# A change to a kernel

A Trainium2 kernel in raw Bass. Each change is traced through the code before it is run; then its result is given, and at the end why.

## The inputs

From the reference program:

~~~python
D_MODEL = 2048
BATCH = 1
SEQ = 256
DEPTH = 1
SGU_WIDTH = D_MODEL // 2
SGU_CHUNK = 128
SGU_GROUPS = 8
SGU_GROUP_DIM = SGU_WIDTH // SGU_GROUPS
HY_WIDTH = D_MODEL // 2
HY_ORDER = 2
HY_SHORT = 3
HY_EMB = 33
HY_BANDS = (HY_EMB - 1) // 2
HY_FILTER_HIDDEN = 64
HY_DIRS = 2
HY_DECAY_TARGET = 1e-2
HY_FAST_DECAY = 0.3
HY_SLOW_DECAY = 1.5
HY_FILTER_INIT_SCALE = 0.05
N_BRANCHES = 2
D_FF = 4 * D_MODEL
IN_WIDTH = 2 * SGU_WIDTH + (HY_ORDER + 1) * HY_WIDTH + N_BRANCHES * D_MODEL
N_MOD = 6
DEEPNORM_ALPHA = (2.0 * DEPTH) ** 0.25
DEEPNORM_BETA = (8.0 * DEPTH) ** -0.25
LN_EPS = 1e-5
DEPTH_2 = 2
PLE_DIM = 256
POOL_EXPAND = 2
E_POOL = POOL_EXPAND * D_MODEL
POOL_WINDOWS = (2, 4, 8, 16)
N_POOL_GROUPS = len(POOL_WINDOWS)
G_POOL = E_POOL // N_POOL_GROUPS
N_HEADS = D_MODEL // 128
Q_RANK = 512
KV_RANK = 512
NOPE_DIM = 128
ROPE_DIM = 64
V_DIM = 128
QK_DIM = NOPE_DIM + ROPE_DIM
E_MLA = N_HEADS * V_DIM
ROPE_THETA = 10000.0
Q_BLOCK = 128
NEG_INF = -1e30
def setup_inputs(seed=0):
    out = dict(first_inputs(seed))
    for name, value in second_inputs(seed + 1).items():
        if name != "x":
            out[name + "_2"] = value
    return out
def setup_inputs(seed=0):
    import zlib
    import numpy as np
    out = dict(_drawn_inputs(seed))
    spreads = {}
    factors = {'b_ada': 4.589,
     'b_in': 8.0,
     'sgu_ln_g': 8.0,
     'sgu_ln_b': 8.0,
     'sgu_b': 8.0,
     'hy_conv_b': 8.0,
     'hy_w1': 5.372,
     'hy_b1': 8.0,
     'hy_w2': 4.528,
     'hy_b2': 8.0,
     'hy_freq': 8.0,
     'hy_w3': 4.513,
     'b_o': 4.278,
     'b_m1': 8.0,
     'b_m2': 3.976,
     'post_norm_2': 2.74,
     'pool_scale_2': 3.306,
     'mla_q_norm_2': 5.577,
     'mla_kv_norm_2': 3.804,
     'ple_norm_2': 23.172}
    for name, (base, spread) in spreads.items():
        noise = np.random.default_rng([zlib.crc32(name.encode()), seed]).standard_normal(out[name].shape)
        drawn = base * np.exp(spread * noise) if base else spread * noise
        out[name] = __import__('jax').numpy.asarray(drawn.astype(out[name].dtype))
    for name, factor in factors.items():
        out[name] = (out[name] * factor).astype(out[name].dtype)
    return out
~~~

## The kernel

This version passes the check below. Parts that the changes do not touch are left out, as marked.

~~~python
from contextlib import ExitStack
import math
import numpy as np
import concourse.bass as bass
from concourse import mybir
from concourse.alu_op_type import AluOpType as ALU
F32 = mybir.dt.float32
F32R = mybir.dt.float32r
I32 = mybir.dt.int32
ACT = mybir.ActivationFunctionType
AX = mybir.AxisListType
ds = bass.ds
P = 128
S = 256
D = 2048
KT = D // P
W1 = D // 2
FF = 4 * D
CH = 512
UNIT = 2048
HALF = UNIT // 2
SLOTS = 4
# ... lines 23 to 26 left out
NOPE, ROPE, VD = 128, 64, 128
# ... lines 28 to 30 left out
HID = 64
# ... lines 32 to 43 left out
    dft = np.stack([cos_tf, -sin_tf, (cos_tf / S).T, (-sin_tf / S).T])
# ... lines 45 to 53 left out
        for to in range(S):
# ... lines 55 to 57 left out
    freq = (10000.0 ** (-np.arange(0, ROPE, 2, dtype=np.float32) / ROPE))[None, :]
# ... lines 59 to 76 left out
        self.first, self.rounds, self.chunks = first, rounds, chunks
# ... lines 78 to 101 left out
    def half(self, i, j):
        return self._line(lambda r: 2 * self.kinds[:self.first + r * self.length + j].count("w"), i)
    def half_slot(self, j, half):
        return (2 * self.kinds[:self.first + j].count("w") + half) % SLOTS
# ... lines 106 to 108 left out
    for name, rounds, chunks in STREAM:
# ... lines 110 to 122 left out
def block_kernel(nc, a, out):
    ctx = ExitStack()
    ST = stages()
    def sem(name):
        return ctx.enter_context(nc.semaphore(name))
    ctx.enter_context(nc.sbuf_tensor("slab", [P, 207 * KB // 4], F32))
    def at(name, kb, shape, dt=F32):
        return nc.alloc_sbuf_tensor_at(name, [P, *shape], dt, offset=16512 + int(kb * KB))
    raw = [at(f"raw{i}", 8 * i, [UNIT]) for i in range(SLOTS)]
    w_hi = [at(f"w_hi{i}", 32 + 4 * i, [HALF], F32R) for i in range(SLOTS)]
    w_lo = [at(f"w_lo{i}", 48 + 4 * i, [HALF], F32R) for i in range(SLOTS)]
# ... lines 134 to 141 stand in the diff
    window = at("window", 140, [2, W1])
    w3 = at("w3", 148, [4 * W1])
# ... lines 144 to 151 left out
    spec_out = [at("spec_out0", 180, [4, CH]), at("spec_out1", 190, [4, CH])]
# ... lines 153 to 173 stand in the diff
    ln_b = at("ln_b", 160, [D])
# ... lines 175 to 212 left out
    y_fm = [at(f"y_fm{i}", 190 + 4 * i, [4, S]) for i in range(2)]
# ... lines 214 to 223 stand in the diff
    ones = at("ones", 204.125, [2])
# ... lines 225 to 233 left out
    freq = at("freq", 189, [ROPE // 2])
# ... lines 235 to 239 left out
    sm_max = at("sm_max", 206.75, [4, 2])
# ... lines 241 to 251 stand in the diff
    lo_split = sem("lo_split")
    first_done = sem("first_done")
    half_used = sem("half_used")
# ... lines 255 to 258 left out
    mod_ready = sem("mod_ready")
    pair_empty = sem("pair_empty")
    wide_empty = sem("wide_empty")
    fm_full = sem("fm_full")
    fm_empty = sem("fm_empty")
    fm_hi = sem("fm_hi")
    fm_lo = sem("fm_lo")
# ... lines 266 to 285 left out
    spec_stored = [sem(f"spec_stored{i}") for i in range(2)]
    bias_full = [sem(f"bias_full{i}") for i in range(2)]
# ... lines 288 to 293 left out
    std_ready = sem("std_ready")
# ... lines 295 to 311 stand in the diff
    hy_gated = sem("hy_gated")
    gate_sig = sem("gate_sig")
    gate_stored = [sem(f"gate_stored{i}") for i in range(2)]
    gate_loaded = [sem(f"gate_loaded{i}") for i in range(2)]
    mix_ready = sem("mix_ready")
# ... lines 317 to 359 left out
    o_ready = sem("o_ready")
# ... lines 361 to 367 stand in the diff
    IN_COLS = ([W1, W1 + CH, 0, CH] + [2 * W1 + W1 * part_n + CH * b for b in range(2) for part_n in range(3)] +
               [5 * W1 + CH * n for n in range(8)])
    def chunk_end(st, i, c):
        pattern = "".join(f + r for f, r in st.chunks[:c + 1])
        return st.half(i, pattern.rindex("w")) + 2
# ... lines 373 to 387 left out
    def _(sync):
        def load(st, i, j, src):
            slot = st.slot(j)
            kind = st.pattern[j]
# ... lines 392 to 399 left out
            dst = raw[slot][:, 0:size]
            if len(src.shape) == 3:
                dst = dst.rearrange("p (k n) -> p k n", k=src.shape[1])
            sync.dma_start(dst, src).then_inc(raw_full[slot], 16)
        def by_chunk(w, q, col, kts=4, width=CH):
# ... lines 405 to 408 left out
        def ada(n, block_n):
# ... lines 410 to 418 stand in the diff
        for i in range(8):
# ... lines 420 to 422 left out
        chunk = 0
        kk = 0
        for name in ("in_vu", "in_h", "in_h2", "in_g"):
            st = ST[name]
            for i in range(st.rounds):
                w = 0
                for j, kind in enumerate(st.pattern):
                    if kind == "a":
                        load(st, i, j, ada(kk % 16, 2 + kk // 16))
# ... lines 432 to 438 stand in the diff
        st = ST["mix"]
        w = b = 0
        for j, kind in enumerate(st.pattern):
# ... lines 442 to 448 left out
        def rows(st, w):
            rounds(sync, st, lambda i: [load(st, i, j, by_row(w, i * st.length + j)) for j in range(st.length)])
        st = ST["w_o"]
# ... lines 452 to 486 left out
        st = ST["pool_g"]
# ... lines 488 to 502 left out
        st = ST["mla_in"]
# ... lines 504 to 520 left out
    def _(pool):
        steps = [0]
        def then(ins):
            steps[0] += 1
            ins.then_inc(g_step, 1)
            pool.wait_ge(g_step, steps[0])
# ... lines 527 to 531 left out
        def start_acc(b):
            buf = acc[ADA_ACC[b]]
            nc.gpsimd.memset(buf[:], 0.0).then_inc(acc_zeroed, 1)
            pool.wait_ge(acc_zeroed, b + 1)
            col = ADA_COLS[b] * D
            pool.dma_start(buf[0:1, :], a["b_ada"][:, col:col + D]).then_inc(acc_ready[ADA_ACC[b]], 16)
# ... lines 538 to 540 left out
        for it in range(4):
# ... lines 542 to 545 left out
            nc.gpsimd.tensor_tensor(h_bwd[:], h_fwd[:], h_bwd[:], ALU.subtract).then_inc(filt_sum, 1)
        pool.wait_ge(spec_mm, 4)
        pool.dma_start(sgu_g[:], a["sgu_ln_g"][0].partition_broadcast(P)).then_inc(sgu_consts, 16)
# ... lines 549 to 626 stand in the diff
            for g in range(2):
# ... lines 628 to 633 stand in the diff
        pool.wait_ge(fm_full, 12)
        pool.wait_ge(mix_ready, 4)
        pool.dma_start(ln_g[:], a["ln1_g"][0].partition_broadcast(P)).then_inc(ln_consts, 16)
        pool.dma_start(ln_b[:], a["ln1_b"][0].partition_broadcast(P)).then_inc(ln_consts, 16)
        def pre_add(bias, gate, ready):
            then(nc.gpsimd.tensor_tensor(bias[:], bias[:], gate[:], ALU.mult))
            for t in range(2):
                then(nc.gpsimd.tensor_scalar(res[:, t], res[:, t], ALPHA, 1.0, ALU.mult, ALU.mult))
                nc.gpsimd.tensor_tensor(res[:, t], res[:, t], bias[:], ALU.add).then_inc(pre_ready, 1)
        pool.wait_ge(mod_ready, 4)
# ... lines 644 to 677 left out
        pool.wait_ge(fm_full, 67)
        pool.dma_start(post_g1[:], a["post_norm_2"][1].partition_broadcast(P)).then_inc(post_in[1], 16)
    @block.tensor
    def _(pe):
        mm = nc.tensor.matmul
        def products(st, i, j, half, kt, hi, lo, banks, first, last, tiles=(0, 1)):
            slot = st.half_slot(j, half)
            pe.wait_ge(lo_split, st.half(i, j) + half + 1)
            for c in range(2):
                wh, wl = (w[slot][:, c * CH:(c + 1) * CH] for w in (w_hi, w_lo))
                k = kt + c if isinstance(kt, int) else kt[0]
# ... lines 689 to 695 stand in the diff
            if 1 in tiles:
                ins.then_inc(half_used, 1)
            elif last and half == 1:
                ins.then_inc(first_done, 1)
        def pair(m):
# ... lines 701 to 707 stand in the diff
            kt = 0
            for kind in "".join(st.chunks[c]):
# ... lines 710 to 715 stand in the diff
            slot = g % 2 if slot is None else slot
            if not isinstance(g, int) or g >= 2:
                pe.wait_ge(fm_empty, g - 1)
            for k in range(4):
                for t in range(2):
                    ins = nc.tensor.transpose(fm_ps[slot][:, k, t * P:(t + 1) * P],
                                              src[:, t, (4 * q + k) * P:(4 * q + k + 1) * P], ident[:])
            ins.then_inc(fm_full, 1)
        def wide_products(st, s, hi, lo, kts, jit=False, kt0=0):
            def body(i):
                j = 0
                for c, kinds in enumerate(st.chunks):
# ... lines 728 to 734 left out
                    for q, tiles in ([(q, (0, 1)) for q in range(whole)] +
                                     [(q, (t,)) for t in range(2) for q in range(whole, len(loads))]):
                        kt = 4 * (c % 2) + q if jit else kt0 + 4 * n + q
# ... lines 738 to 747 left out
        def turn_heads(g, q):
# ... lines 749 to 753 left out
            ins.then_inc(fm_full, 1)
        def ada_sum(b, bank):
            pe.wait_ge(ada_added, 16 * (b + 1))
            for k in range(KT):
                ins = mm(ps[:, bank, k:k + 1], acc[ADA_ACC[b]][:, k * P:(k + 1) * P], ones[:, 0:1],
                         start=True, stop=True)
            ins.then_inc(ada_summed, 1)
# ... lines 761 to 766 stand in the diff
        mm(ps[0:HID, 0, 0:S], w1[0:EMB, :], feats[0:EMB, :], start=True, stop=True).then_inc(hid_mm, 1)
        pe.wait_ge(hid_sin, 1)
        mm(ps[0:HID, 0, 0:S], w2[0:HID, :], hid_arg[0:HID, :], start=True, stop=True).then_inc(hid_mm, 1)
# ... lines 770 to 776 left out
        for it in range(4):
# ... lines 778 to 780 left out
            for d in range(2):
                for t in range(2):
                    col = (2 * d + o) * W1 + c * CH
# ... lines 784 to 807 left out
        def first_chunk(st, groups, kts=KT):
            for g in range(4):
                pe.wait_ge(fm_lo, groups + g + 1)
# ... lines 811 to 814 left out
        st = ST["in_vu"]
        pe.wait_ge(mod_ready, 2)
        first_chunk(st, 0)
        chunk(st, 0, 1, 1, 1, x_hi, x_lo)
        chunk(st, 1, 0, 2, 2, x_hi, x_lo)
        chunk(st, 1, 1, 3, 3, x_hi, x_lo)
# ... lines 821 to 827 stand in the diff
                ins = mm(ps[:, 4 + 2 * t + g // 4, (g % 4) * P:(g % 4 + 1) * P], sgu_wT[:, g],
                         vu[:, 0, t, g * P:(g + 1) * P], start=True, stop=True)
# ... lines 830 to 881 stand in the diff
        pe.wait_ge(mix_ready, 4)
        turn(11, mixed[1], 0)
        pe.wait_ge(pair_empty, 26)
# ... lines 885 to 888 left out
        st = ST["w_o"]
        pe.wait_ge(mod_ready, 4)
        pe.wait_ge(fm_empty, 12)
# ... lines 892 to 897 left out
        st = ST["m1a"]
# ... lines 899 to 925 left out
        st = ST["pool_u"]
# ... lines 927 to 990 left out
        st = ST["mla_in"]
# ... lines 992 to 997 left out
        st = ST["k_pe"]
        pe.wait_ge(pair_empty, 71)
        for half in range(2):
# ... lines 1001 to 1012 left out
        for name, which, kts, m in (("w_uq", 0, 6, 73), ("w_ukv", 1, 8, 79)):
# ... lines 1014 to 1091 left out
    def _(act):
        steps = [0]
        def then(ins):
            steps[0] += 1
            ins.then_inc(s_step, 1)
            act.wait_ge(s_step, steps[0])
        def round_unit(st, i, j):
            for half in range(2):
                h = st.half(i, j) + half
                if half == 0:
                    act.wait_ge(raw_full[st.slot(j)], st.landed(i, j))
                if not isinstance(h, int) or h >= SLOTS:
                    act.wait_ge(half_used, h - (SLOTS - 1))
# ... lines 1105 to 1111 stand in the diff
            for c, (front, rest) in enumerate(st.chunks):
                for n, kind in enumerate(front + rest):
                    if n == len(front):
                        hook(i, c)
                    if kind == "w":
                        round_unit(st, i, j)
# ... lines 1118 to 1123 stand in the diff
            group_read(g, s, read)
            group_round(g, s, hi)
        def group_read(g, s, read):
            y = y_fm[s % 2]
# ... lines 1128 to 1134 stand in the diff
                for k in range(4):
                    ins = read(k, y[:, k], ps_g[:, k])
            ins.then_inc(fm_empty, 1)
        def group_round(g, s, hi):
            act.wait_ge(fm_empty, g + 1)
            nc.scalar.copy(hi, y_fm[s % 2][:]).then_inc(fm_hi, 1)
# ... lines 1141 to 1147 left out
        def rows(name):
            return a[name].rearrange("a (k p) -> (a k) p", p=P)
        vectors = [
            (ident[:], a["k_ident"]), (rows_a[0:64, :], rows("b_m1")), (rows_a[64:96, :], rows("pre_norm_2")),
            (rows_a[96:128, :], rows("ple_norm_2")), (pos_i[0:2, :], rows("positions_2")),
            (rows_b[0:32, :], rows("pool_scale_2")), (rows_b[32:36, :], rows("mla_q_norm_2")),
            (rows_b[36:40, :], rows("mla_kv_norm_2")), (rows_b[40:48, :], a["sgu_b"][0]),
# ... lines 1155 to 1160 stand in the diff
            (freq[:], a["k_freq"][0].partition_broadcast(P)), (w3[0:HID, :], a["hy_w3"][0]),
# ... lines 1162 to 1167 left out
        for dst, src in vectors:
            act.dma_start(dst, src).then_inc(vectors_in, 16)
        for n, (dst, src) in enumerate(matrices):
# ... lines 1171 to 1182 left out
        for it in range(4):
            act.wait_ge(spec_mm, it + 1)
            slot = 1 - it % 2
            if it >= 2:
                act.wait_ge(spec_stored[slot], 16)
            to = spec_out[slot][:].rearrange("p a n -> p (a n)")
# ... lines 1189 to 1191 left out
        def in_vu(i, c):
# ... lines 1193 to 1195 left out
            act.wait_ge(mod_ready, 2)
            act.wait_ge(spec_stored[1], 32)
            for q in range(4):
                group(q, q, x_hi[:, 4 * q:4 * q + 4, :], affine(mod[:, 1], mod[:, 0], q))
        def gelu(n):
            act.wait_ge(pair_empty, n + 1)
            part = vu[:, n // 2, :, (n % 2) * CH:(n % 2 + 1) * CH]
            nc.scalar.activation(part, part, ACT.Gelu).then_inc(gelu_done, 1)
# ... lines 1204 to 1233 stand in the diff
            act.wait_ge(gate_sig, n + 1)
            act.dma_start(gate_dram[:, n * CH:(n + 1) * CH].rearrange("(t p) n -> p t n", p=P), gate_out[n % 2][:]) \
                .then_inc(gate_stored[n % 2], 16)
        def in_g(i, c):
            n = 2 * i + c
# ... lines 1239 to 1259 stand in the diff
        run(ST["mix"], 0, mix_hook)
        st = ST["w_o"]
        run(st, 0, lambda i, c: [group(g, g, x_hi[:, 4 * (g - 8):4 * (g - 7), :], None) for g in (10, 11)]
# ... lines 1263 to 1271 left out
        def root_of_var(n):
            for t in range(2):
# ... lines 1274 to 1276 left out
                nc.scalar.activation(rstd[:, 0, t:t + 1], rstd[:, 0, t:t + 1], ACT.Sqrt, scale=1.0 / D,
                                     bias=eps[:, 1:2]).then_inc(std_ready, 1)
# ... lines 1279 to 1474 left out
    def _(dve):
        steps = [0]
        tt, tsc, stt = nc.vector.tensor_tensor, nc.vector.tensor_scalar, nc.vector.scalar_tensor_tensor
        def then(ins):
            steps[0] += 1
            ins.then_inc(v_step, 1)
            dve.wait_ge(v_step, steps[0])
# ... lines 1482 to 1498 left out
        def run(st, i, hook, ada=None, before=None):
            j = n_a = 0
            if before and isinstance(i, int) and i == 0:
                before()
            for c, (front, rest) in enumerate(st.chunks):
                for n, kind in enumerate(front + rest):
                    if n == len(front):
                        hook(i, c)
                    if kind == "w":
                        rest_unit(st, i, j)
                    else:
                        block_n, kk = ada(i, n_a)
                        add_ada(st, i, j, block_n, kk)
                        n_a += 1
                    j += 1
                if not rest:
                    hook(i, c)
        def no(i, c):
            pass
        def group_rest(s, hi, lo):
            dve.wait_ge(fm_hi, s + 1)
            tt(lo, y_fm[s % 2][:], hi.bitcast(F32), ALU.subtract).then_inc(fm_lo, 1)
        dve.wait_ge(vectors_in, 16 * N_VECTORS)
        nc.vector.tensor_copy(pos_f[0:2, :], pos_i[0:2, :]).then_inc(pos_ready, 1)
# ... lines 1523 to 1528 stand in the diff
        then(tt(cond[:], sig_c[:], fm_b[:, COL["c"]:COL["c"] + KT], ALU.mult))
        def sine_arg(buf, n, k):
            then(tsc(n, buf, INV_2PI, MAGIC, ALU.mult, ALU.add))
# ... lines 1532 to 1535 left out
        def hidden(layer):
            dve.wait_ge(hid_mm, layer + 1)
            bias = fm_b[0:HID, COL["b1"] + layer:COL["b1"] + layer + 1]
            freq = fm_b[0:HID, COL["freq"]:COL["freq"] + 1]
# ... lines 1540 to 1555 left out
        st = ST["ada"]
        for i in range(8):
# ... lines 1558 to 1563 left out
            if i == (1, 3, 4, 5)[3]:
                dve.wait_ge(ada_summed, 1)
# ... lines 1566 to 1571 stand in the diff
        def in_vu(i, c):
            if i or c:
# ... lines 1574 to 1576 left out
            tsc(mod[:, 1], ps[:, 1, 0:KT], 1.0, None, ALU.add).then_inc(mod_ready, 1)
            for q in range(4):
# ... lines 1579 to 1589 stand in the diff
            out_of_pair(ST["in_g"], n // 2, n % 2, 10 + n, gate_out[n % 2][:])
        st = ST["in_vu"]
# ... lines 1592 to 1603 left out
        def sgu_norm2():
# ... lines 1605 to 1607 left out
            for t in range(2):
# ... lines 1609 to 1611 left out
                tt(v, v, sgu_b[:], ALU.add).then_inc(vn_ready, 1)
        def in_h(i, c):
            n = 2 * i + c
# ... lines 1615 to 1621 stand in the diff
                sgu_norm2()
        st = ST["in_h"]
        for i in range(2):
            run(st, i, in_h, lambda i, n: (2, 8 + 4 * i + n))
        def sgu_gate():
            dve.wait_ge(gelu_done, 4)
            for t in range(2):
                dve.wait_ge(sgu_mm, t + 1)
                for g in range(8):
                    u = vu[:, 1, t, g * P:(g + 1) * P]
                    ins = stt(out=u, in0=ps[:, 4 + 2 * t + g // 4, (g % 4) * P:(g % 4 + 1) * P],
# ... lines 1633 to 1639 stand in the diff
        def multiply(n):
# ... lines 1641 to 1665 stand in the diff
                gate_out_(n - 1)
# ... lines 1667 to 1669 left out
                regate(n // 2 - 1)
# ... lines 1671 to 1676 stand in the diff
        st = ST["mix"]
        def mix_out(i, branch):
            n = i % 2
            dve.wait_ge(half_used, chunk_end(ST["mix"], 0, 2 * i + branch))
            banks = ps[:, 2 * branch:2 * branch + 2, :]
            if branch == 0:
                dve.wait_ge(gate_loaded[n], 32 * (i // 2 + 1))
                if i >= 2:
                    dve.wait_ge(fm_full, 8 + i - 1)
                tt(mixed[n][:], banks, gate_in[n][:, 0], ALU.mult).then_inc(pair_empty, 1)
            else:
                tt(mix_b[:], banks, gate_in[n][:, 1], ALU.mult).then_inc(pair_empty, 1)
                dve.wait_ge(pair_empty, 18 + 2 * i + 2)
                tt(mixed[n][:], mixed[n][:], mix_b[:], ALU.add).then_inc(mix_ready, 1)
        def mix_hook(_, n):
            i, c = n // 2, n % 2
# ... lines 1693 to 1701 stand in the diff
                mix_out(i - 1, 1)
                if i >= 2:
                    group_rest(8 + i - 2, x_hi[:, 4 * (i - 2):4 * (i - 1), :], x_lo[:, 4 * (i - 2):4 * (i - 1), :])
# ... lines 1705 to 1729 left out
        def copy_pair(st, i, c, slot, to, free=None):
# ... lines 1731 to 1736 left out
        st = ST["w_o"]
# ... lines 1738 to 2006 left out
~~~

## The check

Each version is built for the chip and then run in the instruction-level simulator with its race detector on. The run must end, and the outputs must be finite and agree with the reference within bounds. A version can fail by a data race, a semaphore race, a deadlock, NaN or inf, wrong values, a read of memory that it has not written, or a refusal by the build. The simulator fills memory that was never written with NaN and refuses most reads of bytes that still belong to an earlier tile. The race detector takes semaphore waits and drains, with what follows from them, as order. Queue order serves between TensorE's matmuls and transposes, except in the row-tile case below; on another engine it does not order a compute instruction's write after an earlier compute instruction's read, whatever the distance. It also counts as data races, when nothing orders them, two engines on one PSUM bank and 32-partition quadrant, reads included; two matmuls from different row tiles of one tiling mode into one bank and quadrant; and two Pool instructions in which different Q7 cores both read or both write the same 16 partitions, the cores being counted from each operand's start partition. A wait on an engine's compute instruction covers its earlier compute instructions. Most reads of SBUF or PSUM bytes last written under another tensor's name are refused, padding included.

## Change 1, to the kernel above

~~~diff
--- before.py
+++ after.py
@@ -134,8 +134,8 @@
     res = at("res", 64, [2, D])
     x_hi = at("x_hi", 80, [KT, S], F32R)
     x_lo = at("x_lo", 96, [KT, S], F32R)
-    ya_hi = at("ya_hi", 64, [W1 // P, S], F32R)
-    ya_lo = at("ya_lo", 72, [W1 // P, S], F32R)
+    ya_hi = at("ya_hi", 148, [W1 // P, S], F32R)
+    ya_lo = at("ya_lo", 156, [W1 // P, S], F32R)
     acc = [at("ada_acc0", 112, [D]), at("ada_acc1", 120, [D])]
     dft = at("dft", 128, [4, 2, S])
     sgu_wT = at("sgu_wT", 136, [8, P])
@@ -153,21 +153,16 @@
     vu = at("vu", 140, [2, 2, W1])
     sgu_g = at("sgu_g", 156, [W1])
     sgu_b = at("sgu_b", 160, [W1])
-    zh_out = [at(f"zh_out{i}", 164 + 4 * i, [2, CH]) for i in range(2)]
-    shift = [at(f"shift{i}", 64 + 8 * i, [2, 2, CH]) for i in range(2)]
-    conv_w = at("conv_w", 172, [4, CH])
+    z_fm = [at(f"z_fm{i}", 176 + 4 * i, [4, S]) for i in range(2)]
+    hy = [at(f"hy{i}", 64 + 100 * i, [3, 4, S]) for i in range(2)]
+    hy_r = [at(f"hy_r{i}", 64 + 100 * i, [3, 4, S], F32R) for i in range(2)]
+    hy_tm = at("hy_tm", 76, [2, CH])
     spec = at("spec", 136, [4, CH])
-    prod = at("prod", 144, [4, CH])
-    part = at("part", 152, [2, CH])
-    hy_v = [at(f"hy_v{i}", 156 + 12 * i, [2, CH]) for i in range(2)]
-    hy_x = [at(f"hy_x{i}", 160 + 4 * i, [2, CH]) for i in range(2)]
-    yb_hi = at("yb_hi", 172, [W1 // P, S], F32R)
-    yb_lo = at("yb_lo", 180, [W1 // P, S], F32R)
-    gate_out = [at(f"gate_out{i}", 180 + 4 * i, [2, CH]) for i in range(2)]
-    skip = at("skip", 188, [CH])
-    gate_in = [at(f"gate_in{i}", 136 + 8 * i, [2, 2, CH]) for i in range(2)]
-    mixed = [at(f"mixed{i}", 152 + 4 * i, [2, CH]) for i in range(2)]
-    mix_b = at("mix_b", 160, [2, CH])
+    prod_re = at("prod_re", 144, [2, CH])
+    gate_out = [at("gate_out0", 184, [2, CH]), at("gate_out1", 176, [2, CH])]
+    gate_in = [at("gate_in0", 136, [2, 2, CH]), at("gate_in1", 180, [2, 2, CH])]
+    mixed = [at("mixed0", 144, [2, CH]), at("mixed1", 164, [2, CH])]
+    mix_b = at("mix_b", 76, [2, CH])
     normed = at("normed", 136, [2, D])
     bias_o = at("bias_o", 128, [D])
     ln_g = at("ln_g", 152, [D])
@@ -214,10 +209,12 @@
     sgu_raw = at("sgu_raw", 190, [8, P])
     rows_a = at("rows_a", 194, [P])
     rows_b = at("rows_b", 194.5, [P])
+    rows_c = at("rows_c", 195, [P])
     bias_bc = [at(f"bias_bc{i}", 198 + 2 * i, [CH]) for i in range(2)]
     ident = at("ident", 202, [P])
     fm_a = at("fm_a", 202.5, [P])
     fm_b = at("fm_b", 203, [P])
+    fm_c = at("fm_c", 189.5, [120])
     mod = at("mod", 203.5, [6, KT])
     cond = at("cond", 204, [KT])
     sig_c = at("sig_c", 204.0625, [KT])
@@ -241,11 +238,11 @@
     sm_sum = at("sm_sum", 206.78125, [4, 2])
     sm_inv = at("sm_inv", 206.8125, [4, 2])
     ss = at("ss", 206.84375, [2, 2])
-    COL = dict(pool_scale=0, q_norm=32, kv_norm=36, sgu_b=40, c=48, ln1_g=64, ln1_b=80, b1=96, b2=97, freq=98)
+    COL = dict(pool_scale=0, q_norm=32, kv_norm=36, sgu_b=40, c=48, ln1_g=64, ln1_b=80, b1=96, b2=97, freq=98, skip=100)
+    CONV = dict(z=0, w=24, b=96)
     ps = ctx.enter_context(nc.psum_tensor("ps", [P, 8, CH], F32))
     fm_ps = [ps[:, 4 + 2 * g:6 + 2 * g, :].rearrange("p a (b s) -> p (a b) s", s=S) for g in range(2)]
     spec_dram = nc.dram_tensor("spec_dram", [2, 2, P, 4 * CH], F32).ap()
-    conv_dram = nc.dram_tensor("conv_dram", [6, P, 2 * CH], F32).ap()
     gate_dram = nc.dram_tensor("gate_dram", [S, 2 * D], F32).ap()
     raw_full = [sem(f"raw_full{i}") for i in range(SLOTS)]
     hi_split = sem("hi_split")
@@ -295,17 +292,11 @@
     vn_ready = sem("vn_ready")
     sgu_mm = sem("sgu_mm")
     sgu_out = sem("sgu_out")
-    shifted = [sem(f"shifted{i}") for i in range(2)]
-    edges_set = sem("edges_set")
-    row_set = sem("row_set")
-    conv_read = sem("conv_read")
+    z_fm_ready = sem("z_fm_ready")
     conv_done = sem("conv_done")
-    conv_w_in = sem("conv_w_in")
-    conv_stored = sem("conv_stored")
-    hy_v_in = sem("hy_v_in")
-    hy_x_in = [sem(f"hy_x_in{i}") for i in range(2)]
+    tm_full = sem("tm_full")
+    tm_ready = sem("tm_ready")
     spec_in = sem("spec_in")
-    skip_in = sem("skip_in")
     hy_f = sem("hy_f")
     hy_prod = sem("hy_prod")
     hy_i = sem("hy_i")
@@ -361,7 +352,7 @@
     out_stored = sem("out_stored")
     RES_END = 10
     block = ctx.enter_context(nc.Block())
-    N_VECTORS = 15
+    N_VECTORS = 19
     ADA_COLS = [0, 1, 3, 2, 4, 5]
     ADA_ACC = [0, 1, 1, 0, 1, 0]
     ADA_NTH = [1, 1, 2, 2, 3, 3]
@@ -410,9 +401,9 @@
             col = ADA_COLS[block_n] * D
             return w_ada[:, ds(n, 1), col:col + D]
         def load_bias(n, col):
-            slot = n % 2 if isinstance(n, int) else None
+            slot = n % 2
             if n >= 2:
-                sync.wait_ge(pair_empty, n - 1)
+                sync.wait_ge(pair_empty, min(n - 1, 3) if n <= 11 else n - 1)
             sync.dma_start(bias_bc[slot][:], a["b_in"][0, col:col + CH].partition_broadcast(P)) \
                 .then_inc(bias_full[slot], 16)
         st = ST["ada"]
@@ -432,7 +423,7 @@
                         kk += 1
                         continue
                     load(st, i, j, by_chunk(w_in, w % 4, IN_COLS[chunk]))
-                    if w % 4 == 2:
+                    if w % 4 == 2 and name in ("in_vu", "in_g"):
                         load_bias(chunk, IN_COLS[chunk])
                     w += 1
                     chunk += w % 4 == 0
@@ -549,78 +540,30 @@
         pool.dma_start(sgu_b[:], a["sgu_ln_b"][0].partition_broadcast(P)).then_inc(sgu_consts, 16)
         pool.wait_ge(mod_ready, 2)
         start_acc(2)
-        def load_conv_w(n):
-            col = IN_COLS[4 + n] - 2 * W1
-            pool.dma_start(conv_w[:, 0:3], a["hy_conv_w"][0, :, col:col + CH].partition_broadcast(P)) \
-                .then_inc(conv_w_in, 16)
-            pool.dma_start(conv_w[:, 3], a["hy_conv_b"][0, col:col + CH].partition_broadcast(P)) \
-                .then_inc(conv_w_in, 16)
-        def load_block(n, dst, done):
-            pool.dma_start(dst.rearrange("p t n -> p (t n)"), conv_dram[n]).then_inc(done, 16)
+        start_acc(3)
         def load_spec(n):
             b, o = n // 2, n % 2
-            for slot in range(2 if n == 0 else 0):
-                pool.wait_ge(spec_stored[slot], 32)
             pool.dma_start(spec[:].rearrange("p a n -> p (a n)"), spec_dram[o, b]).then_inc(spec_in, 16)
-        def load_skip(n):
-            b, o = n // 2, n % 2
-            pool.dma_start(skip[:], a["hy_skip"][0, o, b * CH:(b + 1) * CH].partition_broadcast(P)) \
-                .then_inc(skip_in, 16)
-        pool.wait_ge(fm_full, 4)
-        for i in range(2):
-            nc.gpsimd.memset(shift[i][96:P, 1, 1], 0.0).then_inc(edges_set, 1)
-        load_conv_w(0)
-        for n in range(6):
-            if n == 1:
-                start_acc(3)
-            if n == 3:
-                pool.wait_ge(vn_ready, 2)
-                pool.wait_ge(conv_stored, 32)
-                load_block(0, hy_v[0][:], hy_v_in)
-                load_block(1, hy_x[0][:], hy_x_in[0])
-            if n == 4:
-                pool.wait_ge(fm_full, 6)
-                load_spec(0)
-                load_skip(0)
-            pool.wait_ge(conv_w_in, 32 * (n + 1))
-            pool.wait_ge(shifted[n % 2], 64 * (n // 2 + 1))
-            now, before, after = zh_out[n % 2][:], shift[n % 2][:, 0], shift[n % 2][:, 1]
-            nc.gpsimd.memset(shift[n % 2][0:1, 0, 0], 0.0).then_inc(row_set, 1)
-            pool.wait_ge(row_set, n + 1)
-            w = [conv_w[:, j:j + 1, :].to_broadcast([P, 2, CH]) for j in range(4)]
-            nc.gpsimd.tensor_tensor(before, before, w[0], ALU.mult)
-            nc.gpsimd.tensor_tensor(after, after, w[2], ALU.mult)
-            then(nc.gpsimd.tensor_tensor(now, now, w[1], ALU.mult))
-            nc.gpsimd.tensor_tensor(before, before, now, ALU.add).then_inc(conv_read, 1)
-            pool.wait_ge(conv_read, n + 1)
-            then(nc.gpsimd.tensor_tensor(before, before, after, ALU.add))
-            nc.gpsimd.tensor_tensor(before, before, w[3], ALU.add).then_inc(conv_done, 1)
-            pool.wait_ge(conv_done, n + 1)
-            pool.dma_start(conv_dram[n].rearrange("p (t n) -> p t n", t=2), before).then_inc(conv_stored, 16)
-            if n < 5:
-                load_conv_w(n + 1)
-            if n == 4:
-                pool.wait_ge(conv_stored, 64)
-                load_block(2, hy_x[1][:], hy_x_in[1])
-        load_block(3, hy_v[1][:], hy_v_in)
+        for slot in range(2):
+            pool.wait_ge(spec_stored[slot], 32)
+        pool.wait_ge(fm_full, 6)
+        load_spec(0)
         pool.wait_ge(mod_ready, 3)
         start_acc(4)
-        for n in range(1, 4):
-            pool.wait_ge(hy_prod, n)
-            load_spec(n)
-            pool.wait_ge(hy_gated, n)
-            load_skip(n)
-            if n == 1:
-                pool.wait_ge(conv_stored, 96)
-                load_block(4, hy_x[0][:], hy_x_in[0])
-            if n == 2:
-                load_block(5, hy_x[1][:], hy_x_in[1])
+        pool.wait_ge(hy_i, 1)
+        load_spec(1)
+        pool.wait_ge(fm_full, 7)
+        load_spec(2)
+        pool.wait_ge(hy_i, 2)
+        load_spec(3)
         for i in range(4):
             if i >= 2:
                 pool.wait_ge(mix_ready, i - 1)
             if i < 2:
-                pool.wait_ge(hy_prod if i == 0 else hy_gated, 4)
+                pool.wait_ge(fm_full, 8)
                 pool.wait_ge(gate_stored[i], 48)
+                if i:
+                    pool.wait_ge(gate_stored[0], 64)
             if i == 2:
                 for g in range(2):
                     pool.wait_ge(gate_stored[g], 64)
@@ -628,6 +571,7 @@
                 pool.dma_start(gate_in[i % 2][:, g],
                                gate_dram[:, g * D + i * CH:g * D + (i + 1) * CH].rearrange("(t p) n -> p t n", p=P)) \
                     .then_inc(gate_loaded[i % 2], 16)
+        pool.wait_ge(hy_gated, 4)
         pool.dma_start(bias_o[:], a["b_o"][0].partition_broadcast(P)).then_inc(bias_o_in, 16)
         pool.wait_ge(half_used, end(ST["mix"]))
         pool.dma_start(res[:], a["x"][0].rearrange("(t p) n -> p t n", p=P)).then_inc(x_again, 16)
@@ -689,7 +633,8 @@
                 start, stop = (first and c == 0, last and c == 1) if isinstance(kt, int) else (first, last)
                 for t in tiles:
                     bank = banks(c, t)
-                    xh, xl = (x[:, k, t * P:(t + 1) * P] for x in (hi, lo))
+                    xh, xl = (x(k)[:, t * P:(t + 1) * P] if callable(x) else x[:, k, t * P:(t + 1) * P]
+                              for x in (hi, lo))
                     mm(bank, xh, wl, start=start, stop=False)
                     mm(bank, xh, wh, start=False, stop=False)
                     ins = mm(bank, xl, wh, start=False, stop=stop)
@@ -701,7 +646,7 @@
             return lambda c, t: ps[:, 2 * m + t, :]
         def wide(half):
             return lambda c, t: ps[:, 4 * t + 2 * half + c, :]
-        def chunk(st, i, c, m, m_static, hi, lo, kts=KT):
+        def chunk(st, i, c, m, m_static, hi, lo, kts=KT, middle=None):
             j = sum(len(f + r) for f, r in st.chunks[:c])
             if not isinstance(m, int) or m >= 2:
                 pe.wait_ge(pair_empty, m - 1)
@@ -710,6 +655,30 @@
                 if kind == "w":
                     for half in range(2):
                         products(st, i, j, half, kt, hi, lo, pair(m_static % 2), kt == 0, kt + 2 == kts)
+                        kt += 2
+                    if middle and kt == KT // 2:
+                        middle()
+                j += 1
+        def chunk_fm(st, i, c, m):
+            j = sum(len(f + r) for f, r in st.chunks[:c])
+            pe.wait_ge(pair_empty, m - 1)
+            kt = 0
+            for kind in "".join(st.chunks[c]):
+                if kind == "w":
+                    for half in range(2):
+                        slot = st.half_slot(j, half)
+                        pe.wait_ge(lo_split, st.half(i, j) + half + 1)
+                        for e in range(2):
+                            k = kt + e
+                            for ct in range(4):
+                                wh, wl = (w[slot][:, e * CH + ct * P:e * CH + (ct + 1) * P] for w in (w_hi, w_lo))
+                                to = ps[:, 2 * (m % 2) + ct // 2, ct % 2 * S:(ct % 2 + 1) * S]
+                                mm(to, wl, x_hi[:, k, :], start=k == 0 and ct % 2 == 0, stop=False,
+                                   skip_group_check=True)
+                                mm(to, wh, x_hi[:, k, :], start=False, stop=False, skip_group_check=True)
+                                ins = mm(to, wh, x_lo[:, k, :], start=False, stop=k == KT - 1,
+                                         skip_group_check=True)
+                        ins.then_inc(half_used, 1)
                         kt += 2
                 j += 1
         def turn(g, src, q, slot=None):
@@ -761,6 +730,7 @@
         pe.wait_ge(vectors_in, 16 * N_VECTORS)
         nc.tensor.transpose(ps[:, 4, 0:P], rows_a[:], ident[:])
         nc.tensor.transpose(ps[:, 4, P:2 * P], rows_b[:], ident[:])
+        nc.tensor.transpose(ps[:, 4, 3 * P:3 * P + 120], rows_c[0:120, :], ident[0:120, 0:120])
         pe.wait_ge(pos_ready, 1)
         nc.tensor.transpose(ps[:, 4, 2 * P:2 * P + 2], pos_f[0:2, :], ident[0:2, 0:2]).then_inc(setup_tr, 1)
         pe.wait_ge(hidden_in, 64)
@@ -821,7 +791,7 @@
         st = ST["in_h"]
         for i in range(2):
             for c in range(2):
-                chunk(st, i, c, 4 + 2 * i + c, c, x_hi, x_lo)
+                chunk_fm(st, i, c, 4 + 2 * i + c)
         pe.wait_ge(vn_ready, 2)
         for t in range(2):
             for g in range(8):
@@ -830,52 +800,62 @@
             ins.then_inc(sgu_mm, 1)
         st = ST["in_h2"]
         for c in range(2):
-            chunk(st, 0, c, 8 + c, c, x_hi, x_lo)
+            chunk_fm(st, 0, c, 8 + c)
         pe.wait_ge(sgu_out, 1)
         turn(4, vu[:, 1], 0)
         turn(5, vu[:, 1], 1)
         pe.wait_ge(fm_empty, 5)
         ada_sum(2, 4)
-        def forward(n):
+        def turn_signal(n):
             b, o = n // 2, n % 2
             if n == 0:
-                pe.wait_ge(mod_ready, 3)
                 pe.wait_ge(fm_empty, 6)
+            if o == 0:
+                pe.wait_ge(conv_done, 3 * b + 1)
             else:
                 pe.wait_ge(hy_gated, n)
-            if o == 0:
-                pe.wait_ge(hy_v_in, 16 * (b + 1))
+            for t in range(2):
+                for ct in range(4):
+                    ins = nc.tensor.transpose(ps[:, 6 + t, ct * P:(ct + 1) * P], hy[b][:, 0, ct, t * P:(t + 1) * P],
+                                              ident[:])
+            ins.then_inc(tm_full, 1)
+        def forward(n):
+            pe.wait_ge(tm_ready, n + 1)
+            if n == 0:
+                pe.wait_ge(mod_ready, 3)
+            else:
+                pe.wait_ge(hy_gated, n)
             for m in range(2):
                 for f in range(2):
                     for t in range(2):
-                        ins = mm(ps[:, 4 + 2 * m + f, :], dft[:, m, t, f * P:(f + 1) * P], hy_v[b][:, t, :],
+                        ins = mm(ps[:, 4 + 2 * m + f, :], dft[:, m, t, f * P:(f + 1) * P], hy_tm[:, t, :],
                                  start=t == 0, stop=t == 1)
             ins.then_inc(hy_f, 1)
         def inverse(n):
             pe.wait_ge(hy_prod, n + 1)
-            for t in range(2):
-                for m in range(2):
+            for ct in range(4):
+                for m, part in enumerate((prod_re[:], spec[:, 2:4])):
                     for f in range(2):
-                        ins = mm(ps[:, 4 + t, :], dft[:, 2 + m, f, t * P:(t + 1) * P], prod[:, 2 * m + f, :],
-                                 start=m + f == 0, stop=m + f == 2)
-            ins.then_inc(hy_i, 1)
+                        ins = mm(ps[:, 4 + ct // 2, ct % 2 * S:(ct % 2 + 1) * S], part[:, f, ct * P:(ct + 1) * P],
+                                 dft[:, 2 + m, f, :], start=m + f == 0, stop=m + f == 2)
+            ins.then_inc(fm_full if n % 2 else hy_i, 1)
         st = ST["in_g"]
         for n in range(8):
-            chunk(st, n // 2, n % 2, 10 + n, n, x_hi, x_lo)
+            chunk(st, n // 2, n % 2, 10 + n, n, x_hi, x_lo,
+                  middle=(lambda n=n: turn_signal(n // 2)) if n % 2 == 0 else None)
             if n % 2 == 0:
                 forward(n // 2)
             else:
                 inverse(n // 2)
-        turn(6, hy_v[0], 0, slot=1)
+        def yb(part):
+            return lambda k: hy_r[k // 4][:, part, k % 4, :]
         st = ST["mix"]
         pe.wait_ge(fm_lo, 6)
         for i in range(4):
             chunk(st, 0, 2 * i, i * 2 + 18, 0, ya_hi, ya_lo, W1 // P)
             if i == 0:
-                pe.wait_ge(hy_gated, 4)
-                turn(7, hy_v[1], 0, slot=0)
                 pe.wait_ge(fm_lo, 8)
-            chunk(st, 0, 2 * i + 1, i * 2 + 19, 1, yb_hi, yb_lo, W1 // P)
+            chunk(st, 0, 2 * i + 1, i * 2 + 19, 1, yb(1), yb(2), W1 // P)
             if i:
                 pe.wait_ge(mix_ready, i)
                 turn(8 + i - 1, mixed[(i - 1) % 2], 0)
@@ -1105,7 +1085,7 @@
                 n = st.size // 2
                 nc.scalar.copy(w_hi[st.half_slot(j, half)][:, 0:n], raw[st.slot(j)][:, half * n:(half + 1) * n]) \
                     .then_inc(hi_split, 1)
-        def run(st, i, hook, before=None):
+        def run(st, i, hook, before=None, tail=None):
             j = 0
             if before and isinstance(i, int) and i == 0:
                 before()
@@ -1118,6 +1098,8 @@
                     j += 1
                 if not rest:
                     hook(i, c)
+                if tail:
+                    tail(i, c)
         def no(i, c):
             pass
         def group(g, s, hi, read):
@@ -1128,7 +1110,7 @@
             act.wait_ge(fm_full, g + 1)
             if s >= 2:
                 act.wait_ge(fm_lo, s - 1)
-            ps_g = fm_ps[1 - g % 2 if g in (6, 7) else g % 2]
+            ps_g = fm_ps[g % 2]
             if read is None:
                 ins = nc.scalar.copy(y[:], ps_g)
             else:
@@ -1155,6 +1137,10 @@
             (rows_b[48:64, :], rows("c")), (rows_b[64:80, :], rows("ln1_g")), (rows_b[80:96, :], rows("ln1_b")),
             (rows_b[96:97, 0:HID], a["hy_b1"]), (rows_b[97:98, 0:HID], a["hy_b2"]),
             (rows_b[98:99, 0:HID], a["hy_freq"]),
+            (rows_b[100:116, :], a["hy_skip"][0].rearrange("o (k p) -> (o k) p", p=P)),
+            (rows_c[0:24, :], rows("b_in")[2 * W1 // P:5 * W1 // P]),
+            (rows_c[24:96, :], a["hy_conv_w"][0].rearrange("j (k p) -> (j k) p", p=P)),
+            (rows_c[96:120, :], rows("hy_conv_b")),
         ]
         matrices = [
             (feats[0:EMB, :], a["k_feats"]), (w1[0:EMB, :], a["hy_w1"][0]), (w2[0:HID, :], a["hy_w2"][0]),
@@ -1204,30 +1190,40 @@
         st = ST["in_vu"]
         for i in range(2):
             run(st, i, in_vu)
-        def shift_tokens(n):
-            act.wait_ge(pair_empty, 4 + n + 1)
+        def conv_column(name, n, ct, tap=0):
+            col = CONV[name] + 24 * tap + n % 3 * (W1 // P) + n // 3 * 4 + ct
+            return fm_c[:, col:col + 1]
+        def conv_center(n):
+            act.wait_ge(half_used, chunk_end(ST["in_h"], n // 2, n % 2) if n < 4 else chunk_end(ST["in_h2"], 0, n - 4))
+            act.wait_ge(pair_empty, 4 + n)
+            if n >= 2:
+                act.wait_ge(conv_done, n - 1)
             if n == 0:
-                act.wait_ge(edges_set, 2)
-            if n >= 2:
-                act.wait_ge(conv_stored, 16 * (n - 1))
-            z, to, done = zh_out[n % 2], shift[n % 2], shifted[n % 2]
-            act.dma_start(to[1:P, 0], z[0:P - 1]).then_inc(done, 16)
-            act.dma_start(to[0:1, 0, 1], z[P - 1:P, 0]).then_inc(done, 16)
-            act.dma_start(to[0:P - 1, 1], z[1:P]).then_inc(done, 16)
-            act.dma_start(to[P - 1:P, 1, 0], z[0:1, 1]).then_inc(done, 16)
+                act.wait_ge(fm_full, 4)
+                act.wait_ge(spec_stored[0], 32)
+            z = z_fm[n % 2]
+            for ct in range(4):
+                ins = nc.scalar.activation(z[:, ct], ps[:, 2 * (n % 2) + ct // 2, ct % 2 * S:(ct % 2 + 1) * S],
+                                           ACT.Identity, bias=conv_column("z", n, ct))
+            ins.then_inc(pair_empty, 1)
+            act.wait_ge(pair_empty, 5 + n)
+            for ct in range(4):
+                ins = nc.scalar.activation(hy[n // 3][:, n % 3, ct], z[:, ct], ACT.Identity,
+                                           scale=conv_column("w", n, ct, 1), bias=conv_column("b", n, ct))
+            ins.then_inc(z_fm_ready, 1)
         def sgu_std(i, c):
             n = 2 * i + c
             if n == 0:
                 gelu(3)
             else:
-                shift_tokens(n - 1)
+                conv_center(n - 1)
             if n == 2:
                 act.wait_ge(var_ready, 1)
                 nc.scalar.activation(rstd[:, 0], rstd[:, 0], ACT.Sqrt).then_inc(std_ready, 1)
         st = ST["in_h"]
         for i in range(2):
             run(st, i, sgu_std)
-        run(ST["in_h2"], 0, lambda i, c: shift_tokens(3 + c))
+        run(ST["in_h2"], 0, lambda i, c: conv_center(3 + c))
         def gate(n):
             act.wait_ge(pair_empty, 10 + n + 1)
             nc.scalar.activation(gate_out[n % 2][:], gate_out[n % 2][:], ACT.Sigmoid).then_inc(gate_sig, 1)
@@ -1239,21 +1235,28 @@
             if n == 0:
                 for q in range(2):
                     group_read(4 + q, 4 + q, None)
-                shift_tokens(5)
+                conv_center(5)
             else:
                 gate(n - 1)
             if n == 3:
-                act.wait_ge(conv_stored, 96)
                 for q in range(2):
                     group_round(4 + q, 4 + q, ya_hi[:, 4 * q:4 * q + 4, :])
+            if n == 5:
+                yb_round(0)
+        def signal_copy(n):
+            act.wait_ge(tm_full, n + 1)
+            nc.scalar.copy(hy_tm[:], ps[:, 6:8, :]).then_inc(tm_ready, 1)
+        def yb_round(b):
+            act.wait_ge(hy_gated, 2 * b + 2)
+            nc.scalar.copy(hy_r[b][:, 1], hy[b][:, 0]).then_inc(fm_hi, 1)
         st = ST["in_g"]
         for i in range(4):
-            run(st, i, in_g)
+            run(st, i, in_g, tail=lambda i, c: signal_copy(i) if c == 0 else None)
         def mix_hook(_, c):
             if c == 0:
                 gate(7)
-            if c < 2:
-                group(6 + c, 6 + c, yb_hi[:, 4 * c:4 * c + 4, :], None)
+            if c == 0:
+                yb_round(1)
             elif c % 2 == 0 and c >= 4:
                 i = c // 2 - 2
                 group(8 + i, 8 + i, x_hi[:, 4 * i:4 * i + 4, :], None)
@@ -1523,6 +1526,7 @@
         dve.wait_ge(setup_tr, 1)
         then(nc.vector.tensor_copy(pos[:], ps[:, 4, 2 * P:2 * P + 2]))
         nc.vector.tensor_copy(fm_a[:], ps[:, 4, 0:P])
+        nc.vector.tensor_copy(fm_c[:], ps[:, 4, 3 * P:3 * P + 120])
         nc.vector.tensor_copy(fm_b[:], ps[:, 4, P:2 * P]).then_inc(vectors_out, 1)
         dve.wait_ge(vectors_out, 1)
         dve.wait_ge(c_sig, 1)
@@ -1566,6 +1570,8 @@
                 nc.vector.tensor_copy(mod[:, 0], ps[:, 6, 0:KT]).then_inc(mod_ready, 1)
         def out_of_pair(st, i, c, m, out_):
             dve.wait_ge(half_used, chunk_end(st, i, c))
+            if m == 10:
+                dve.wait_ge(pair_empty, 10)
             dve.wait_ge(bias_full[m % 2], 16 * (m // 2 + 1))
             bias = bias_bc[m % 2][:].unsqueeze(1).to_broadcast([P, 2, CH])
             tt(out_, ps[:, 2 * (m % 2):2 * (m % 2) + 2, :], bias, ALU.add).then_inc(pair_empty, 1)
@@ -1579,11 +1585,19 @@
                 group_rest(q, x_hi[:, 4 * q:4 * q + 4, :], x_lo[:, 4 * q:4 * q + 4, :])
         def vu_out(m):
             out_of_pair(ST["in_vu"], m // 2, m % 2, m, vu[:, m // 2, :, (m % 2) * CH:(m % 2 + 1) * CH])
-        def zh_out_(n):
-            st, i = (ST["in_h"], n // 2) if n < 4 else (ST["in_h2"], 0)
-            if n >= 2:
-                dve.wait_ge(conv_read, n - 1)
-            out_of_pair(st, i, n % 2, 4 + n, zh_out[n % 2][:])
+        def conv_sides(n):
+            dve.wait_ge(z_fm_ready, n + 1)
+            z, to = z_fm[n % 2], hy[n // 3]
+            col = n % 3 * (W1 // P) + n // 3 * 4
+            for tap in (0, 2):
+                for ct in range(4):
+                    o, i = to[:, n % 3, ct], z[:, ct]
+                    o, i = (o[:, 1:S], i[:, 0:S - 1]) if tap == 0 else (o[:, 0:S - 1], i[:, 1:S])
+                    w = CONV["w"] + 24 * tap + col + ct
+                    ins = stt(out=o, in0=i, scalar=fm_c[:, w:w + 1], in1=o, op0=ALU.mult, op1=ALU.add)
+                if tap == 0:
+                    then(ins)
+            ins.then_inc(conv_done, 1)
         def gate_out_(n):
             if n >= 2:
                 dve.wait_ge(gate_stored[n % 2], 16 * (n // 2))
@@ -1615,7 +1629,7 @@
             if n == 0:
                 vu_out(3)
             else:
-                zh_out_(n - 1)
+                conv_sides(n - 1)
             if n == 1:
                 sgu_norm()
             if n == 3:
@@ -1633,7 +1647,7 @@
                               scalar=fm_b[:, COL["sgu_b"] + g:COL["sgu_b"] + g + 1], in1=u, op0=ALU.add, op1=ALU.mult)
             ins.then_inc(sgu_out, 1)
         def in_h2(i, c):
-            zh_out_(3 + c)
+            conv_sides(3 + c)
             if c == 0:
                 sgu_gate()
         run(ST["in_h2"], 0, in_h2)
@@ -1641,25 +1655,37 @@
             dve.wait_ge(hy_f, n + 1)
             dve.wait_ge(spec_in, 16 * (n + 1))
             re, im = ps[:, 4:6, :], ps[:, 6:8, :]
-            k_re, k_im, o_re, o_im = spec[:, 0:2], spec[:, 2:4], prod[:, 0:2], prod[:, 2:4]
-            tt(o_re, re, k_re, ALU.mult)
-            then(tt(part[:], im, k_im, ALU.mult))
-            then(tt(o_re, o_re, part[:], ALU.subtract))
-            tt(o_im, re, k_im, ALU.mult)
-            then(tt(part[:], im, k_re, ALU.mult))
-            tt(o_im, o_im, part[:], ALU.add).then_inc(hy_prod, 1)
+            k_re, k_im = spec[:, 0:2], spec[:, 2:4]
+            tt(prod_re[:], re, k_re, ALU.mult)
+            then(tt(hy_tm[:], im, k_im, ALU.mult))
+            tt(prod_re[:], prod_re[:], hy_tm[:], ALU.subtract)
+            tt(k_im, re, k_im, ALU.mult)
+            then(tt(hy_tm[:], im, k_re, ALU.mult))
+            tt(k_im, k_im, hy_tm[:], ALU.add).then_inc(hy_prod, 1)
         def regate(n):
-            dve.wait_ge(hy_i, n + 1)
-            dve.wait_ge(skip_in, 16 * (n + 1))
-            dve.wait_ge(hy_x_in[n % 2], 16 * (n // 2 + 1))
-            y = hy_v[n // 2][:]
-            then(tt(y, y, skip[:].unsqueeze(1).to_broadcast([P, 2, CH]), ALU.mult))
-            then(tt(y, y, ps[:, 4:6, :], ALU.add))
-            tt(y, y, hy_x[n % 2][:], ALU.mult).then_inc(hy_gated, 1)
+            b, o = n // 2, n % 2
+            if o:
+                dve.wait_ge(fm_full, 7 + b)
+            else:
+                dve.wait_ge(hy_i, b + 1)
+                dve.wait_ge(conv_done, 3 * b + 3)
+            for ct in range(4):
+                y, col = hy[b][:, 0, ct], COL["skip"] + 8 * o + 4 * b + ct
+                ins = stt(out=y, in0=y, scalar=fm_b[:, col:col + 1], in1=ps[:, 4 + ct // 2, ct % 2 * S:(ct % 2 + 1) * S],
+                          op0=ALU.mult, op1=ALU.add)
+            if o:
+                ins.then_inc(fm_empty, 1)
+                dve.wait_ge(fm_empty, 7 + b)
+            else:
+                then(ins)
+            tt(hy[b][:, 0], hy[b][:, 0], hy[b][:, 1 + o], ALU.mult).then_inc(hy_gated, 1)
+        def yb_rest(b):
+            dve.wait_ge(fm_hi, 7 + b)
+            tt(hy_r[b][:, 2], hy[b][:, 0], hy_r[b][:, 1].bitcast(F32), ALU.subtract).then_inc(fm_lo, 1)
         def in_g(i, c):
             n = 2 * i + c
             if n == 0:
-                zh_out_(5)
+                conv_sides(5)
                 dve.wait_ge(ada_summed, 3)
                 nc.vector.tensor_copy(mod[:, 2], ps[:, 4, 0:KT]).then_inc(mod_ready, 1)
             else:
@@ -1671,6 +1697,8 @@
             if n == 3:
                 for q in range(2):
                     group_rest(4 + q, ya_hi[:, 4 * q:4 * q + 4, :], ya_lo[:, 4 * q:4 * q + 4, :])
+            if n == 5:
+                yb_rest(0)
         st = ST["in_g"]
         for i in range(4):
             run(st, i, in_g, lambda i, n: (3, 4 * i + n))
@@ -1693,9 +1721,7 @@
             if n == 0:
                 gate_out_(7)
                 regate(3)
-            if n < 2:
-                dve.wait_ge(gate_stored[n], 64)
-                group_rest(6 + n, yb_hi[:, 4 * n:4 * n + 4, :], yb_lo[:, 4 * n:4 * n + 4, :])
+                yb_rest(1)
             if c == 1:
                 mix_out(i, 0)
             elif i:
~~~

### Trace

1. Hunks in order.
- Buffers: `ya_hi`/`ya_lo` move to 148/156 KB. `z_fm`, `hy`, `hy_r` (alias of `hy`), `hy_tm` and `prod_re` are new; gate, mix and mixed buffers move; `rows_c` is at 195, `fm_c` at 189.5.
- Tables and semaphores: `COL` gains skip, `CONV` is new, `conv_dram` goes. `z_fm_ready`, `tm_full` and `tm_ready` come in; the shift, store and skip semaphores go. `N_VECTORS` goes 15 to 19.
- Sync: `load_bias` gets a new wait and is issued only for `in_vu` and `in_g`.
- Pool: the convolution and block loads go; the `load_spec` waits change.
- PE: `products` takes callables; `chunk_fm`, `turn_signal`, a new `inverse` and a `rows_c` transpose appear; turns 6 and 7 go.
- ACT: `conv_center`, `signal_copy`, `yb_round`, a `tail` hook, four vector loads.
- DVE: `conv_sides`, in-place products, a new `regate`, `yb_rest`, and a `pair_empty` 10 wait at m=10.

2. Setup vectors. Four entries are added (one in `rows_b`, three in `rows_c`), so 15+4=19. `rows_c` rows 0:24, 24:96 and 96:120 are all loaded before the transpose of `rows_c[0:120, :]`. Its output, columns 384..503 of bank 4, is clear of the other three transposes (0..255 and 256..257). DVE copies it to `fm_c` ahead of the `vectors_out` increment. Neighbours of 189.5 KB and 195 KB are partly in left-out lines. Indices: part n%3, block n//3; w = 24+24*tap+8*part+4*b+ct, at most 95; b starts at 96. They agree.

3. `chunk_fm` bits. For k=0, ct=0 has start=True and clears its bank's bits; ct=1 has start False and overwrites cleared bits in the other half. ct=2 and 3 repeat this one bank on. Is a second start clearing a live group? No: `k == 0 and ct % 2 == 0` gives one start per bank, one of the two ways that the Trainium skill's PSUM page gives for groups open at once in a bank.

4. `pair_empty` counts. `vu_out` gives 4 on DVE. `conv_center(0)` waits 4 and gives 5, and so on to `conv_center(5)`, which gives 10. PE m=6 waits 5 (pair 0 read by center 0); m=10 waits 9 (center 4, pair 0); m=11 waits 10 (center 5, pair 1). Could DVE's m=10 increment mix with ACT's? `if m == 10: dve.wait_ge(pair_empty, 10)` orders them.

5. Convolution. ACT writes `z`, waits for its own last increment, writes the centre of `hy` and raises `z_fm_ready`. DVE waits n+1, does tap 0 over [1:S], then `then(ins)`, then tap 2 over [0:S-1]. Reuse of `z_fm[n % 2]` waits `conv_done` n-1, which is sides(n-2). z_fm1 (180..184 KB) overlaps spec_out0 (180..188 KB), and `act.wait_ge(spec_stored[0], 32)` covers the stores. Scalars are [P,1] columns of `fm_c`, and the operands of DVE's taps are SBUF.

6. Bias loads, by hand. Chunks number 0..3 for in_vu, 4..7 for in_h, 8..9 for in_h2 and 10..17 for in_g. The new condition is `if w % 4 == 2 and name in ("in_vu", "in_g"):`. `chunk` still advances, so `load_bias` runs for n = 0,1,2,3,10,11,...,17. Each load adds 16 to `bias_full[n % 2]`.

First question: may load 11 overwrite `bias_bc[1]` while m=3 still reads it? `min(n - 1, 3)` waits only 3, whereas m=3's read raises 4. The raw-slot wait that would cover it sits in `load`, whose lines are left out. This cannot be settled from the wait alone.

7. Second question: what does the reader wait for? `out_of_pair` keeps `dve.wait_ge(bias_full[m % 2], 16 * (m // 2 + 1))`.
- m=0: wait 16, load 0 gives 16. m=1: the same on slot 1.
- m=2: wait 32, loads 0 and 2 give 32. m=3: wait 32, loads 1 and 3 give 32.
- m=10: wait 16*(5+1)=96. Slot 0 has had loads 0, 2 and 10, so it holds 48.

Before the change, loads 4, 6 and 8 supplied the missing 48. The convolution outputs no longer take the bias from `bias_bc`, and those loads are gone, but the target still counts them.

8. Can later loads lift slot 0 to 96? That needs loads 12, 14 and 16 as well. `load_bias(12)` waits `pair_empty` n-1 = 11, since 12 > 11 takes the else branch. `pair_empty` stands at 10 after `conv_center(5)`, and the 11th increment is the `tt` in `out_of_pair` for m=10, which sits behind the wait for 96. DVE waits for sync's load and sync waits for DVE's increment: a closed cycle.

Could another engine give the 11th? ACT's `gate(0)` waits `pair_empty` 11, and mix outputs come later on DVE. Every printed increment of `bias_full` is in `load_bias`. The cycle does not depend on timing.

9. Does DVE reach m=10? In in_g the n=0 hook runs `conv_sides(5)` and the mod copy; a later hook calls `gate_out_(0)`. Its predecessors need `ada_sum(2, 4)`, which PE issues before in_g, and `z_fm_ready` 6, which ACT gives in its n=0 hook. Nothing stops it earlier, so DVE arrives and stays.

10. Remaining places, briefly. `turn_signal(0)` writes banks 6 and 7 after `fm_empty` 6. For n=2 it waits `conv_done` 4, and the readers of those banks in product 1 are covered because PE had waited `hy_prod` 2 in `inverse(1)`. `hy_tm` alternates ACT write, PE read (`tm_ready`), DVE write (`hy_f`), then ACT again after PE's `hy_prod` wait. `spec` is reloaded after `hy_i` 1, `fm_full` 7 and `hy_i` 2, each the inverse that reads it. `regate` has one PSUM input per instruction, which is legal.

11. `yb`: `hy_r[b][:, 1]` and `[:, 2]` are written and read under `hy_r`; `hy[b][:, 0]` stays under `hy`. `yb_round` waits `hy_gated` 2b+2, past both reads of the gates. `fm_hi` and `fm_lo` go 6, 7, 8, matching waits 7+b and 8. `fm_empty` 7 and 8 come from DVE, after PE's wait for 6 and before group 8. `ya_lo` over `sgu_g`/`sgu_b` follows `vn_ready`, PE, `fm_full` and `fm_hi`. No fault here.

12. Weighing. The `bias_full` target of 96 against a reachable 48 at m=10 is certain on every schedule. The load 11 wait of 3 is only a possible race, and it lies behind a left-out wait. Forecast: the run should stop making progress at the first gate output, with DVE on `bias_full[0]` and sync on `pair_empty` 11, so a deadlock.

Verdict before the run: it deadlocks (chance of passing: 4 in 100).

### Result

The version deadlocked.

~~~text
DeadlockException: Deadlock detected!
simulate(): machine quiescent with 42 timeline(s) still parked — deadlock:
  core 0 I-13070: parked on SemWait { wait: SyncWait { sync_type: semaphore, id: 114, ant_name: Some("pair_empty"), wait_mode: sem_ge_imm, wait_value: Some(11), wait_reg: None }, receive_overhead_ns: 8 }
  core 0 I-16435: parked on SemWait { wait: SyncWait { sync_type: semaphore, id: 142, ant_name: Some("bias_full0"), wait_mode: sem_ge_imm, wait_value: Some(96), wait_reg: None }, receive_overhead_ns: 7 }
  core 0 I-1955: parked on SemWait { wait: SyncWait { sync_type: semaphore, id: 161, ant_name: Some("hy_i"), wait_mode: sem_ge_imm, wait_value: Some(1), wait_reg: None }, receive_overhead_ns: 8 }
  core 0 I-4062: parked on SemWait { wait: SyncWait { sync_type: semaphore, id: 105, ant_name: Some("lo_split"), wait_mode: sem_ge_imm, wait_value: Some(93), wait_reg: None }, receive_overhead_ns: 29 }
[cut]
~~~

## Trying a fix

Steps 7 and 8 found it: the message's `bias_full0` 96 is DVE's m=10 wait. The target must skip six removed loads. Load 11 needs four reads; separately, `multiply` rewrites `hy_tm` without ordering the subtract's read.

~~~diff
--- before.py
+++ after.py
@@ -404,5 +404,5 @@
             slot = n % 2
             if n >= 2:
-                sync.wait_ge(pair_empty, min(n - 1, 3) if n <= 11 else n - 1)
+                sync.wait_ge(pair_empty, min(n - 1, 4) if n <= 11 else n - 1)
             sync.dma_start(bias_bc[slot][:], a["b_in"][0, col:col + CH].partition_broadcast(P)) \
                 .then_inc(bias_full[slot], 16)
@@ -1573,5 +1573,5 @@
             if m == 10:
                 dve.wait_ge(pair_empty, 10)
-            dve.wait_ge(bias_full[m % 2], 16 * (m // 2 + 1))
+            dve.wait_ge(bias_full[m % 2], 16 * ((m if m < 4 else m - 6) // 2 + 1))
             bias = bias_bc[m % 2][:].unsqueeze(1).to_broadcast([P, 2, CH])
             tt(out_, ps[:, 2 * (m % 2):2 * (m % 2) + 2, :], bias, ALU.add).then_inc(pair_empty, 1)
@@ -1659,5 +1659,5 @@
             tt(prod_re[:], re, k_re, ALU.mult)
             then(tt(hy_tm[:], im, k_im, ALU.mult))
-            tt(prod_re[:], prod_re[:], hy_tm[:], ALU.subtract)
+            then(tt(prod_re[:], prod_re[:], hy_tm[:], ALU.subtract))
             tt(k_im, re, k_im, ALU.mult)
             then(tt(hy_tm[:], im, k_re, ALU.mult))
~~~

At m=10 and m=11 the target becomes 48, which loads 0, 2, 10 and 1, 3, 11 supply; each later pair adds 16. Load 11 now follows m=3's read, whose increment needs no in_g load. `then` keeps the second `hy_tm` write behind the subtract, a race the deadlock would have hidden. The main remaining risk is an overlap or count in left-out lines, since the spectral stage has not yet run. Chance of passing: 79 in 100.

The patched version failed with a data race.

~~~text
RaceCondition: Single-core race (core 0)
WRITE(mix_b_100) without proper synchronization with prior op WRITE(res_61) that updates x_again to 16, but this WRITE only waited on x_again >= 0. The prior op is SDMA packets on SWDGE queue 0 (qPoolDynamic) engines 0,1,2,3,4,5,6,7,8,9,10,11,12,13,14,15 (#21 on engine 0).
Prior Instruction I-1980 :  PL DMACopy wait:S[half_used]>=176 out=[dt.float32@res_61_set:[[4096, 128], [2048, 2], [1, 2048]]] in=[dt.float32@in_x_set:[[2048, 128], [262144, 2], [1, 2048]]] queue=qPoolDynamic mode=Copy oob_is_err=True cce_op=AluOpType.bypass single_packet=False ant_dge_precooked=False  update:S[x_again]+=16
[cut]
~~~

### A second try, on top of the first

The first fault is gone: the run passes the gates, and a fault that the deadlock hid shows. The message is cut. Its prior write is Pool's load of `res`, I-1980, waiting `half_used` 176; the racing write is `mix_b`. Change 1 moved `mix_b` from 160 KB to 76..80 KB, inside `res` at 64..80 KB. `half_used` says that PE has finished the mix products, not that DVE has finished its last mix work. DVE's last `mix_out(3, 1)` starts on the count of that same last chunk, writes `mix_b` and reads it back in the add that raises `mix_ready` to 4. The load may therefore land before or between these. With `mix_b` left there, the repair must put the load behind that add: a `mix_ready` 4 wait on Pool does, with no new space. The new places at 144 and 164 KB need none: `normed` likely and `ln_b` by its waits come after turn 11.

~~~diff
--- before.py
+++ after.py
@@ -575,4 +575,5 @@
         pool.dma_start(bias_o[:], a["b_o"][0].partition_broadcast(P)).then_inc(bias_o_in, 16)
         pool.wait_ge(half_used, end(ST["mix"]))
+        pool.wait_ge(mix_ready, 4)
         pool.dma_start(res[:], a["x"][0].rearrange("(t p) n -> p t n", p=P)).then_inc(x_again, 16)
         pool.wait_ge(fm_full, 12)
~~~

Four `mix_ready` increments come from the four mix adds, and the last cannot precede the final use of `mix_b`, so the load of `res` is ordered behind it. None of those adds needs `res`, and Pool's next printed wait, `fm_full` 12, itself follows PE's wait for `mix_ready` 4, so no cycle should arise. What remains is a later overlap with a moved buffer, such as `gate_in1` at 180 KB, in left-out lines, or wrong values. Chance of passing: 77 in 100.

The patched version passed the check.

The run confirms both parts: the bias target let the gates pass, and the `mix_ready` wait ended the `res` race; it was not run on a chip. The patch cures. It gives up the overlap of the `res` load with the last mix adds. Waiting for 4 in `load_bias` and the `then` on the subtract were never tested alone. "the spectral stage has not yet run" goes too far: DVE's `half_used` wait for chunk 10 puts `turn_signal(0)` before the stall. The printed `pair_empty` 11 fits ACT's `gate(0)`, and its instruction number, between those of PE's `lo_split` wait and DVE's `bias_full0` wait, makes ACT likely; `load_bias(12)` waits for the same value, but by the code sync stops before it, at a raw-slot wait for DVE.

## Why change 1 failed

A wait's target must not exceed the increments that can arrive before it is passed, and it must be high enough to count the event that the wait is for. Before the change every chunk loaded a bias, so the chunk number was also the load number. The waits on `hy_i` 1 and `lo_split` 93 are likely consequences. The kernel would hang on a chip too: the Trainium skill's page on debugging hangs names unsatisfiable semaphore waits as a cause of hangs.

The second fault has its own rule: a buffer may be refilled only after its last user, and PE's end of work does not show that DVE has finished with it unless PE had waited for that work of DVE. Before the change `mix_b` lay outside `res`, so this pair needed no order. In the check, queue order on DVE does not put a write after an earlier read; the old product kept its subtract inside `then`.

The trace in hindsight. The forecast was right about the deadlock and about DVE's place in it, and steps 7 and 8 decided it. Step 9 rested partly on left-out splitting lines, and the parked wait on `bias_full0` settles that DVE gets there.

Step 6 left load 11 open. No run shows it failing: the code puts load 11 ahead of sync's wait in `load_bias(12)`, the first run names no race on it, and the later ones wait for 4. The old wait for 3 was likely enough, since the raw-slot waits in the left-out part of `load` come much later than m=3.

Step 10 followed `hy_tm` between engines but not DVE's second write after the subtract that reads it, where change 1 has no wait between the two. No run shows that race, because the deadlock came first and the first try already ordered the pair.

The trace also passed over the new place of `mix_b`, which lies inside `res`. The deadlocked run did not reach it; the first try did, and the patched version orders the load behind `mix_ready` 4.

To carry over. When a change drops some loads from a numbered stream, recount every wait whose target is computed from the old number. Compare the first later target with the increments that can arrive before that wait is passed. When it also moves a buffer, check who next fills the new bytes and whether that wait covers the last user.
